# A change to a kernel

A Trainium2 kernel in raw Bass. Each change is traced through the code before it is run; then its result is given, and at the end why.

## The inputs

From the reference program:

~~~python
D_MODEL = 1024
BATCH = 1
SEQ = 512
DEPTH = 2
HEAD_DIM = 64
N_HEADS_A = 8
N_HEADS_B = 8
N_KV_HEADS_B = 2
DILATED_BRANCHES = ((128, 1), (512, 4), (2048, 16))
WINDOW_B = 128
REL_BUCKETS = 32
REL_MAX_DIST = 1024
N_REL_HEADS = N_HEADS_A + N_HEADS_B
D_ATTN_IN = (3 * N_HEADS_A + N_HEADS_B + 2 * N_KV_HEADS_B) * HEAD_DIM
D_ATTN_OUT = (N_HEADS_A + N_HEADS_B) * HEAD_DIM
RWKV_HEAD = 64
RWKV_HEADS = D_MODEL // RWKV_HEAD
DECAY_LORA = 64
AAA_LORA = 64
GATE_LORA = 128
D_FF = 4 * D_MODEL
N_ATTN_LAYERS = (DEPTH + 1) // 2
N_RWKV_LAYERS = DEPTH // 2
NORM_EPS = 1e-6
GN_EPS = 64e-5
NEG_INF = -1e30
F32 = jnp.float32
DEPTH_2 = 1
PLE_DIM = 256
S5_WIDTH = 512
S5_GROUP = 16
S5_GROUPS = S5_WIDTH // S5_GROUP
S5_STATE = 64
S5_DT_MIN = 1e-3
S5_DT_MAX = 1e-1
LRU_WIDTH = 1280
LRU_HEADS = 10
LRU_HEAD_DIM = LRU_WIDTH // LRU_HEADS
LRU_C = 8.0
CONV_WIDTH = 4
IN_COLS = 2 * S5_WIDTH + 2 * LRU_WIDTH + 2 * D_MODEL
_drawn_inputs = setup_inputs
def setup_inputs(seed=0):
    out = dict(first_inputs(seed))
    for name, value in second_inputs(seed + 1).items():
        if name != "x":
            out[name + "_2"] = value
    return out
def setup_inputs(seed=0):
    import zlib
    import numpy as np
    out = dict(_drawn_inputs(seed))
    spreads = {}
    factors = {'attn_sink': 8.0,
     'rk_gn_b': 4.613,
     'rk_w1': 5.709,
     'rk_w2': 6.013,
     's5_a_re_2': 64.0,
     's5_a_im_2': 37.576,
     's5_log_dt_2': 45.056,
     's5_b_re_2': 52.864,
     's5_b_im_2': 54.632,
     's5_c_re_2': 52.768,
     's5_c_im_2': 51.952,
     'conv_b_2': 5.697,
     'lru_b_a_2': 44.761,
     'lru_b_x_2': 8.0,
     'g_post_2': 2.849}
    for name, (base, spread) in spreads.items():
        noise = np.random.default_rng([zlib.crc32(name.encode()), seed]).standard_normal(out[name].shape)
        drawn = base * np.exp(spread * noise) if base else spread * noise
        out[name] = __import__('jax').numpy.asarray(drawn.astype(out[name].dtype))
    for name, factor in factors.items():
        out[name] = (out[name] * factor).astype(out[name].dtype)
    return out
~~~

## The kernel

This version passes the check below. Parts that the changes do not touch are left out, as marked.

~~~python
from contextlib import ExitStack
import numpy as np
import concourse.bass as bass
from concourse import mybir
P = 128
SEQ = 512
D = 1024
DT = D // P
FF = 4 * D
FT = FF // P
HEAD = 64
NORM_EPS = 1e-6
GN_EPS = 64e-5
NEG = -1e30
ARENA = 30800
# ... lines 16 to 24 left out
XT = S5W // P
LRUW = 1280
LT = LRUW // P
CONV = 4
# ... lines 29 to 36 left out
SINK_AT = 4
PAD = SEQ + 2
LPAD = SEQ + CONV - 1
F32 = mybir.dt.float32
F32R = mybir.dt.float32r
ALU = mybir.AluOpType
ACT = mybir.ActivationFunctionType
AX = mybir.AxisListType
DENSE = [
    ("qk", 13, DT), ("v", 5, DT), ("attn_out", DT, DT),
    ("up0a", FT // 2, DT), ("down0a", DT, FT // 2), ("up0b", FT // 2, DT), ("down0b", DT, FT // 2),
    ("r", DT, DT), ("lora_w", 1, DT), ("k", DT, DT), ("lora_a", 1, DT), ("lora_g", 2, DT), ("rv", DT, DT), ("o", DT, DT),
# ... lines 49 to 55 stand in the diff
    for name, n, k in DENSE:
        first_block[name], first_tile[name] = len(last_tile), tile
        units = n * k
        for b in range(-(-units // UPB)):
            last = min(units, (b + 1) * UPB) - 1
            last_tile.append(tile + last // k + 1)
            split += name in SPLIT
            split_count.append(split)
        tile += n
    return first_block, first_tile, last_tile, split_count
FIRST_BLOCK, FIRST_TILE, LAST_TILE, SPLIT_COUNT = plan()
SHAPE = {name: (n, k) for name, n, k in DENSE}
NBLOCKS = len(LAST_TILE)
IN_TILES = ([("s5x", x) for x in range(XT)] + [("lrux", x) for x in range(LT)] + [("gs", x) for x in range(DT)]
            + [("gl", x) for x in range(DT)] + [("s5g", x) for x in range(XT)] + [("lrug", x) for x in range(LT)])
IN_COLUMN = {"s5x": 0, "s5g": XT, "lrux": 2 * XT, "lrug": 2 * XT + LT, "gs": 2 * XT + 2 * LT, "gl": 2 * XT + 2 * LT + DT}
# ... lines 72 to 77 left out
GATED = 2 * DT + XT + LT
# ... lines 79 to 85 left out
for _name, _n in [("norm_g", 8 * DT), ("mu_prev", 6 * DT), ("mu_next", 6 * DT), ("k_k", DT), ("k_a", DT),
                  ("r_k", DT), ("gn_w", DT), ("gn_b", DT), ("w0", 2 * DT), ("a0", 2 * DT), ("g_pre", DT),
                  ("g_post", DT), ("a_re", ST), ("a_im", ST), ("log_dt", ST), ("s5_d", XT),
                  ("conv_w", CONV * LT), ("conv_b", LT), ("b_a", LT), ("b_x", LT), ("lam", LT),
# ... lines 90 to 141 left out
def program(nc, t, out):
    ctx = ExitStack()
    with ctx:
# ... lines 145 to 147 left out
        def sem(name):
            if name not in sems:
                sems[name] = ctx.enter_context(nc.semaphore(name))
            return sems[name]
        def rounded(name, buf, width, first=0, dtype=F32R):
            return nc.alloc_sbuf_tensor_at(name, [P, width], dtype, offset=nc.lookup_mloc(buf).addr + 4 * first)
        ring = sb("ring", RING * BLOCK)
        ring_lo = rounded("ring_lo", ring, RING * BLOCK)
# ... lines 156 to 158 left out
        u_lo = rounded("u_lo", u, DT * PAD)
# ... lines 160 to 164 left out
        der = sb("der", 6 * DT + DT + 8 * ST + 2 * LT)
        s5c = sb("s5c", ST * 2 * 32)
        arena = sb("arena", ARENA)
# ... lines 168 to 170 left out
        top = [0]
        def take(width):
            a = arena[:, top[0]:top[0] + width]
            top[0] += width
            assert top[0] <= ARENA, top[0]
            return a
        def take_rounded(name, width):
            take(width)
            return rounded(name, arena, width, top[0] - width)
        def take_parts(name, width):
            value, low = take(width), rounded(name + "_lo", arena, width, top[0] - width)
            return value, low, take_rounded(name + "_hi", width)
        def bank(b, width=SEQ):
            return ps[:, b * SEQ:b * SEQ + width]
        def tile(buf, i):
            return buf[:, bass.ts(i, SEQ)]
# ... lines 187 to 206 left out
        SP4, SP8 = 56 + 8 * ST, 56 + 8 * ST + LT
        def derived(at, n=1):
            return der[:, at:at + n]
        wbuf = take(DT * SEQ)
        stage0 = top[0]
        qT = take(DT * SEQ)
        kT = take(5 * SEQ)
        vtok = take(4 * 640)
        attnT = take(DT * SEQ)
        bias = [take(SINK_W) for _ in range(4)]
        s_sb = [take(SINK_AT + SEQ) for _ in range(4)]
        p_sb = [take(SINK_AT + SEQ) for _ in range(4)]
# ... lines 219 to 223 left out
        attnT_lo = rounded("attnT_lo", arena, DT * SEQ, bias0 - DT * SEQ)
        attnT_hi = rounded("attnT_hi", arena, DT * SEQ, top[0] - DT * SEQ)
        s5_in = arena[:, bias0:bias0 + ST * 64]
        s5_t = [arena[:, bias0 + ST * (64 + 32 * n):bias0 + ST * (96 + 32 * n)] for n in range(2)]
        tmp0 = bias0 + ST * 128
        top[0] = stage0
        mid, mid_lo, mid_hi = take_parts("mid", FT // 2 * SEQ)
        mlp_u_hi = take_rounded("mlp_u_hi", DT * SEQ)
        relu = [take(SEQ) for _ in range(2)]
        turn_a, turn_b = [take(SEQ) for _ in range(2)], [take(SEQ) for _ in range(2)]
        turn_cs = [take(2 * SEQ) for _ in range(2)]
        top[0] = stage0
        rT = wbuf
        kk = take(DT * SEQ)
        kTr = take(DT * SEQ)
        vTr = take(DT * SEQ)
        lo_w, lo_a = take(SEQ), take(SEQ)
        lo_g = [take(SEQ) for _ in range(2)]
        lora2 = take(6 * P)
        pair0 = top[0]
        mixb = [take(DT * SEQ) for _ in range(2)]
        top[0] = pair0
        ring_hi_values = rounded("ring_hi_values", ring_hi, RING * BLOCK, dtype=F32)
        of_u, of_ring, of_ring_hi = [[b[:, n * SEQ:(n + 1) * SEQ] for n in range(RING * BLOCK // SEQ)]
                                     for b in (u, ring, ring_hi_values)]
        over_mixes = [take(SEQ) for _ in range(2 * DT)]
        beside = [take(SEQ) for _ in range((ARENA - top[0]) // SEQ - 1)] + [rstd[:, :]]
# ... lines 251 to 260 left out
        o_sb, dev = beside[2:4], beside[4:6]
        st_p = [take(CH) for _ in range(2)]
        p_end = [[take(NCH) for _ in range(2)] for _ in range(2)]
        def over_pairs(body):
            def of_pair(i):
                return (lambda per, c=0: i * per + c) if 0 <= i < DT else None
            for i in range(DT):
                body(i % 2, of_pair(i), of_pair(i - 1), of_pair(i + 1))
        def pair_tile(buf, n):
            return buf[:, bass.ds(n(SEQ), SEQ)]
        def pair_col(name, n, d=0):
            return cols[:, bass.ds(n(1, COLS[name] + d * DT), 1)]
# ... lines 273 to 282 stand in the diff
        def s5_pair(j, part):
            at = s5_at + (j % 4 * 4 + 2 * part) * SEQ
            return arena[:, at:at + 2 * SEQ]
        table_at = s5_at + 16 * SEQ
        s5_table = [arena[:, table_at + n * 2 * SEQ:table_at + (n + 1) * 2 * SEQ] for n in range(2)]
        s5b = sq
        sgt = free0[0:2]
        conv = [lrux[:, x * LPAD + CONV - 1:(x + 1) * LPAD] for x in range(LT)]
        conv_sum = free0[6:8]
        lru_a = [u[:, n * SEQ:(n + 1) * SEQ] for n in range(DT)] + free0[6:8]
        rate = [tile(wbuf, n) for n in range(DT)] + [sq[:, n * SEQ:(n + 1) * SEQ] for n in range(2)]
        i_t, fb = free0[2:4], free0[4:6]
        pT = s5g[:, 0:2 * SEQ]
# ... lines 296 to 310 left out
        def tmp(n):
            return arena[:, tmp0 + n * ST:tmp0 + (n + 1) * ST]
        y_ready, y_taken = sem("y_ready"), sem("y_taken")
# ... lines 314 to 316 left out
        def _(sp):
# ... lines 318 to 353 left out
            stream(RING, FIRST_BLOCK["attn_out"] - 1)
# ... lines 355 to 363 left out
            stream(FIRST_BLOCK["attn_out"] - 1, FIRST_BLOCK["attn_out"] + RING)
# ... lines 365 to 368 left out
            stream(FIRST_BLOCK["attn_out"] + RING, FIRST_BLOCK["r"] + RING)
# ... lines 370 to 372 left out
            sp.wait_ge(y_ready, FIRST_TILE["r"])
            load_lora2(0)
            stream(FIRST_BLOCK["r"] + RING, FIRST_BLOCK["o"])
# ... lines 376 to 379 left out
            b0, t0 = FIRST_BLOCK["w_in"], FIRST_TILE["w_in"]
            stream(FIRST_BLOCK["o"], b0 + RING)
# ... lines 382 to 391 left out
            for n in range(RING, len(IN_TILES)):
# ... lines 393 to 395 left out
                sp.wait_ge(y_ready, LAST_TILE[b0 + n - RING])
                slot = (b0 + n) % RING
                sp.dma_start(ring[:, slot * BLOCK:(slot + 1) * BLOCK], t["wall"][b0 + n]).then_inc(landed[slot], 16)
            assert loads == ST
            stream(FIRST_BLOCK["lru"], NBLOCKS)
        @block.tensor
        def _(pe):
            def dense(name, rhs, steps=1, rhs_ready=None, after=None, lead=None, midway=None):
                n, k = SHAPE[name]
                per = n // steps
                b0, t0 = FIRST_BLOCK[name], FIRST_TILE[name]
                def product(i, j, x):
                    unit = j * k + x
                    b = b0 + unit // UPB
                    if unit % UPB == 0 or x == 0:
                        if name in SPLIT:
# ... lines 412 to 419 left out
                    if name in SPLIT:
# ... lines 421 to 426 left out
                def bank_free(i, j):
                    if t0 + j >= 2:
                        pe.wait_ge(y_taken, i * per + (t0 + j - 1))
                def step(i):
                    first = 0
                    if lead is not None:
                        first = LEAD
                        for x in range(k):
                            lead(x)
# ... lines 436 to 441 left out
                    for j in range(first, per):
                        bank_free(i, j)
                        for x in range(k):
                            if midway is not None and x == k // 2:
                                midway(j)
# ... lines 447 to 462 left out
            def tile_before(n):
                return lambda j: mean_square(n, j - 1) if j else None
# ... lines 465 to 479 left out
            dense("qk", lambda x: (tile(attn_u_hi, x), u_lo_tile(x)), lead=split_tile(0))
# ... lines 481 to 515 left out
            pe.wait_ge(y_taken, FIRST_TILE["qk"] + DT + 1)
            scores(0)
            t0, b0 = FIRST_TILE["v"], FIRST_BLOCK["qk"]
            for j in range(5):
                pe.wait_ge(y_taken, t0 + j - 1)
                first = SHAPE["qk"][0] * DT + j * DT
                b = b0 + first // UPB
# ... lines 523 to 534 left out
            pe.wait_ge(y_taken, FIRST_TILE["attn_out"])
# ... lines 536 to 545 left out
            dense("attn_out", lambda x: (tile(attnT_hi, x), tile(attnT_lo, x)),
                  rhs_ready=lambda j, x: pe.wait_ge(sem("attn_split"), 2 * (x % 4) + x // 4 + 1) if j == 0 else None,
                  midway=tile_before(1))
            mean_square(1, DT - 1)
            def mlp(n, first_norm):
                def up(part, **kw):
                    dense(f"up{n}{part}", lambda x: (tile(mlp_u_hi, x), u_lo_tile(x)), **kw)
                def down(half, **kw):
                    dense(f"down{n}{'ab'[half]}", lambda x: (tile(mid_hi, x), tile(mid_lo, x)), rhs_ready=lambda j, x: (
                        pe.wait_ge(sem("mid_split"), FT * n + FT // 2 * half + x + 1) if j == 0 else None), **kw)
                up("a", lead=split_tile(n + 1, first_norm))
                down(0, steps=4)
                up("b", steps=2)
                down(1, midway=tile_before(first_norm + 1))
# ... lines 560 to 590 left out
            for m, (name, _) in enumerate(MIXES):
# ... lines 592 to 598 left out
                if name in ("r", "k", "lora_g"):
                    dense(name, lambda x: tile(mixb[m % 2], x), lead=mix_ready)
                else:
                    dense(name, lambda x: tile(mixb[m % 2], x), rhs_ready=mix_once)
            pe.wait_ge(y_taken, FIRST_TILE["o"])
# ... lines 604 to 646 left out
            def pair(parity, n, prev, nxt):
                F = feats[parity]
# ... lines 649 to 682 left out
                        each_half(B[d], R[d]["TT"], R[d]["X"], l, 1 - d).then_inc(sem("dt_ready"), 1)
# ... lines 684 to 776 left out
            dense("o", lambda x: tile(rT, x), lead=last_outputs, midway=tiles_before)
# ... lines 778 to 781 left out
            def s5_in(p):
# ... lines 783 to 786 left out
                pe.wait_ge(y_taken, FIRST_TILE["w_in"] + p // 2 + 1)
# ... lines 788 to 813 left out
            dense("w_in", lambda x: (tile(in_u_hi, x), u_lo_tile(x)), lead=split_tile(3), after=s5_slot)
            t0, b0 = FIRST_TILE["lru"], FIRST_BLOCK["lru"]
            for n in range(2 * LT):
                pe.wait_ge(y_taken, t0 + n - 1)
                if n % UPB == 0:
                    b = b0 + n // UPB
                    pe.wait_ge(landed[b % RING], 16 * (b // RING + 1))
                at = ((b0 + n // UPB) % RING) * BLOCK + n % UPB * P
                pe.wait_ge(sem("conv_ready"), n // 2 + 1)
                nc.tensor.matmul(bank((t0 + n) % 2), ring[:, at:at + P], conv[n // 2], start=True, stop=True
                                 ).then_inc(y_ready, 1)
            dense("glu", lambda x: tile(s5x, x),
                  rhs_ready=lambda j, x: pe.wait_ge(sem("gelu_ready"), x + 1) if j == 0 else None)
            dense("w_bs", lambda x: tile(s5g, x),
# ... lines 828 to 840 stand in the diff
                if n % 2 == 0 and x >= 2:
                    act.wait_ge(sem("sq_used"), DT * n + x - 1)
                nc.scalar.activation(square_tile(n, x), src, ACT.Square).then_inc(sem("sq_ready"), 1)
            def split_high(b, i=0, step=0):
                slot = slice(b % RING * BLOCK, (b % RING + 1) * BLOCK)
                act.wait_ge(landed[b % RING], i * (16 * step // RING) + 16 * (b // RING + 1))
                nc.scalar.activation(ring_hi[:, slot], ring[:, slot], ACT.Copy).then_inc(sem("weights_high"), 1)
            def split_u_high(n, u_hi):
                for x in range(DT):
                    act.wait_ge(sem("normed"), normed_before(n) + x + 1)
                    nc.scalar.activation(tile(u_hi, x), u_tile(x), ACT.Copy).then_inc(sem("u_high"), 1)
# ... lines 852 to 858 left out
            def pre_norm(n):
                for x in range(DT):
                    if n == 0:
                        act.wait_ge(sem("x_loaded"), 16)
                    else:
                        act.wait_ge(sem("h_ready"), (n // 2 - 1) * DT + x + 1)
                    if n in FOLDED:
                        g = col("norm_g", n * DT + x)
                        nc.scalar.activation(tile(mlp_u_hi, x), tile(h, x), ACT.Copy, scale=g).then_inc(sem("u_high"), 1)
# ... lines 868 to 870 left out
            def take_out(name, n, dst=wbuf, splits=0, splits_next=False):
                for x in range(DT):
                    if splits_next and x >= DT - AHEAD:
                        split_high(FIRST_BLOCK[name] + x + AHEAD)
                    if splits and x + AHEAD < DT + splits:
                        split_high(FIRST_BLOCK[name] + x + AHEAD)
                    act.wait_ge(y_ready, FIRST_TILE[name] + x + 1)
                    squares(n, x, bank((FIRST_TILE[name] + x) % 2))
                    nc.scalar.activation(tile(dst, x), bank((FIRST_TILE[name] + x) % 2), ACT.Copy).then_inc(y_taken, 1)
                    if x == DT - 2:
                        load_root()
                root_mean(n)
            def take_tile(name, x, dst, func=ACT.Copy, **kw):
                act.wait_ge(y_ready, FIRST_TILE[name] + x + 1)
                nc.scalar.activation(dst, bank((FIRST_TILE[name] + x) % 2), func, **kw).then_inc(y_taken, 1)
# ... lines 886 to 891 left out
            for x in range(3, DT):
                squares(0, x, tile(h, x))
                if x < 3 + AHEAD + 1:
                    split_high(x - 3)
# ... lines 896 to 902 left out
            nc.scalar.activation(tmp(10)[:, 0:LT], tmp(9)[:, 0:LT], ACT.Exp, scale=-1.0).then_inc(sem("lam_exp"), 1)
            nc.scalar.activation(tmp(1), derived(TH_, ST), ACT.Sin).then_inc(sem("s5_exp"), 1)
            nc.scalar.activation(tmp(2), derived(TH_, ST), ACT.Sin, scale=0.5).then_inc(sem("s5_exp"), 1)
            for x in range(DT):
                if x:
                    split_high(x + AHEAD)
# ... lines 909 to 911 left out
                act.wait_ge(y_ready, FIRST_TILE["qk"] + x + 1)
                nc.scalar.activation(by_block(tile(qT, x))[:, :, ::-1], by_block(bank((FIRST_TILE["qk"] + x) % 2)), ACT.Copy,
                                     scale=float(HEAD) ** -0.5).then_inc(y_taken, 1)
            for x in range(5):
                split_high(DT + x + AHEAD)
                take_tile("qk", DT + x, tile(kT, x))
            for x in range(5):
                split_high(DT + 5 + x + AHEAD)
# ... lines 920 to 934 left out
            def turned(n):
# ... lines 936 to 938 left out
                nc.scalar.activation(pt_sb[n % 4][:, 0:key_width(n)], bank(4 + n % 2, key_width(n)), ACT.Copy
                                     ).then_inc(sem("pt_taken"), 1)
            def output_high(idx):
                act.wait_ge(sem("o_ready"), 4 * (idx + 1))
                nc.scalar.activation(by_block(tile(attnT_hi, idx // 2 + idx % 2 * 4)), head_output(idx), ACT.Copy
# ... lines 944 to 953 left out
            take_out("attn_out", 1, splits=AHEAD)
            def turn_table(j):
# ... lines 956 to 965 left out
                nc.scalar.activation(c, c, ACT.Copy, scale=-2.0, bias=1.0).then_inc(sem("table_step"), 1)
                act.wait_ge(sem("table_step"), 4 * j + 4)
                act.dma_start(tables_dram[j], cs).then_inc(sem(f"table_stored_{j % 2}"), 16)
            def mlp(n, first_norm):
                split_high(FIRST_BLOCK[f"up{n}a"] + AHEAD)
                pre_norm(first_norm)
                def positive(j, i=0):
                    t0 = FIRST_TILE[f"up{n}{'ab'[j // (FT // 2)]}"] + j % (FT // 2)
                    act.wait_ge(y_ready, i * 8 + (t0 + 1))
                    act.wait_ge(y_taken, i * 8 + (t0 - 1))
                    nc.scalar.activation(relu[j % 2], bank(t0 % 2), ACT.Relu).then_inc(sem("relu_ready"), 1)
                def mid_high(j, i=0):
                    act.wait_ge(sem("mid_ready"), i * 8 + (n * FT + j + 1))
                    at = bass.ds(i * (8 * SEQ) + j % (FT // 2) * SEQ, SEQ)
                    nc.scalar.activation(mid_hi[:, at], mid[:, at], ACT.Copy).then_inc(sem("mid_high"), 1)
                for half, part in enumerate("ab"):
                    b0 = FIRST_BLOCK[f"up{n}{part}"]
                    if half == 0:
                        for j in range(LEAD):
                            positive(j)
                        for j in range(FT // 2):
                            if j:
                                split_high(b0 + j + AHEAD)
# ... lines 989 to 991 left out
                    else:
                        with act.Fori(0, 2) as i:
                            for j in range(8):
                                split_high(b0 + j + AHEAD, i, 8)
                                positive(FT // 2 + j, i)
                                mid_high(FT // 2 + j, i)
                    t0, b0 = FIRST_TILE[f"down{n}{part}"], FIRST_BLOCK[f"down{n}{part}"]
                    for x in range(DT):
                        for b in range(b0 + 2 * x + AHEAD, b0 + 2 * x + 2 + AHEAD):
                            if half == 0 or n == 1 or b < b0 + 2 * DT:
                                split_high(b)
                        if half == 0:
                            act.wait_ge(y_ready, t0 + x + 1)
                            nc.scalar.activation(tile(wbuf, x), bank((t0 + x) % 2), ACT.Copy).then_inc(y_taken, 1)
# ... lines 1006 to 1008 left out
                        else:
                            act.wait_ge(y_taken, t0 + x + 1)
# ... lines 1011 to 1017 left out
            def mix_starts(m):
                name, c = MIXES[m]
                if m >= 2:
                    before = MIXES[m - 2][0]
                    act.wait_ge(y_ready, FIRST_TILE[before] + SHAPE[before][0])
                for x in range(DT):
# ... lines 1024 to 1026 left out
                    nc.scalar.activation(tile(mixb[m % 2], x), u_tile(x), ACT.Copy, scale=der[:, at:at + 1]
# ... lines 1028 to 1036 left out
            def feature(n, F, step, d, b=3):
                act.wait_ge(sem("z_ready"), n(6, 2 * step + d + 1))
                z = bank(4 * d + b)
                if step == 0:
                    nc.scalar.activation(F[d]["al"], z, ACT.Sigmoid, bias=pair_col("w0", n, d)
                                         ).then_inc(sem("z_taken"), 1)
                elif step == 1:
                    nc.scalar.activation(F[d]["be"], z, ACT.Sigmoid, bias=pair_col("a0", n, d)
                                         ).then_inc(sem("z_taken"), 1)
                else:
                    nc.scalar.activation(F[d]["g"], z, ACT.Copy).then_inc(sem("z_taken"), 1)
# ... lines 1048 to 1071 left out
            act.wait_ge(y_taken, FIRST_TILE["lora_g"])
            kk_square(0)
            kk_square(1)
            for x in range(2):
                take_tile("lora_g", x, lo_g[x], ACT.Sigmoid)
# ... lines 1077 to 1103 left out
            def taken(dst, src, name):
                nc.scalar.activation(dst, src, ACT.Copy).then_inc(sem(name), 1)
# ... lines 1106 to 1114 left out
            def pair(parity, n, prev, nxt):
                F, G = feats[parity], feats[1 - parity]
# ... lines 1117 to 1119 left out
                for l in range(1, LEVELS):
# ... lines 1121 to 1123 left out
                    if nxt and l <= 2:
                        features(nxt, G, l - 1, 0)
# ... lines 1126 to 1134 left out
                    if l == 5:
                        act.wait_ge(sem("scores_ready"), n(11, 11))
                        for e in range(2):
                            ins = nc.scalar.activation(of_head(v_u[e], e), of_head(bank(3), e), ACT.Copy)
                        ins.then_inc(sem("v_turned"), 1)
                    if nxt and l in (3, 4):
                        decays(nxt, G, l - 3)
                for j in range(NCH):
# ... lines 1143 to 1145 left out
                    for d in range(2):
                        c = j if d == 0 else NCH - 1 - j
                        act.wait_ge(sem("u_ready"), n(16, 2 * j + d + 1))
                        nc.scalar.activation(v_u[1][0:HEAD, c * CH:(c + 1) * CH], bank(4 * d, 2 * CH)[0:HEAD, CH:2 * CH], ACT.Copy
                                             ).then_inc(sem("u_taken_too"), 1)
                    if nxt and j in (5, 6):
                        if prev:
                            act.wait_ge(sem("dir_gated"), prev(2, 2))
                        feature(nxt, G, 2, j - 5, 1)
# ... lines 1155 to 1165 left out
            take_out("o", 5, kTr, splits_next=True)
            mlp(1, 6)
            split_high(FIRST_BLOCK["w_in"] + AHEAD)
            pre_norm(8)
            split_u_high(8, in_u_hi)
            t0 = FIRST_TILE["w_in"]
            for n, (name, x) in enumerate(IN_TILES):
                if 0 < n < len(IN_TILES) - AHEAD:
                    split_high(FIRST_BLOCK["w_in"] + n + AHEAD)
                act.wait_ge(y_ready, t0 + n + 1)
                src = bank((t0 + n) % 2)
                if name == "s5x":
                    nc.scalar.activation(tile(s5x, x), src, ACT.Copy).then_inc(y_taken, 1)
                elif name == "lrux":
                    nc.scalar.activation(lrux[:, x * LPAD + CONV - 1:(x + 1) * LPAD], src, ACT.Copy).then_inc(y_taken, 1)
                elif name in ("gs", "gl"):
                    nc.scalar.activation(tile(gs if name == "gs" else gl, x), src, ACT.Sigmoid).then_inc(y_taken, 1)
                else:
                    k = n - XT - LT - 2 * DT
                    if k == 0:
                        act.wait_ge(sem("s5_out"), S5_PAIRS)
                    if k >= 2:
                        act.wait_ge(y_taken, t0 + n - 1)
                    nc.scalar.activation(sgt[k % 2], src, ACT.Sigmoid).then_inc(sem("silu_sigmoid"), 1)
# ... lines 1190 to 1193 left out
            t0 = FIRST_TILE["lru"]
            act.wait_ge(y_taken, t0)
            act.wait_ge(sem("gelu_ready"), XT)
            for x in range(LT):
                act.wait_ge(y_ready, t0 + 2 * x + 1)
                nc.scalar.activation(rate[x], bank((t0 + 2 * x) % 2), ACT.Sigmoid, bias=col("b_a", x)).then_inc(y_taken, 1)
                act.wait_ge(y_ready, t0 + 2 * x + 2)
                if x >= 2:
                    act.wait_ge(sem("lru_in"), x - 1)
                nc.scalar.activation(i_t[x % 2], bank((t0 + 2 * x + 1) % 2), ACT.Sigmoid, bias=col("b_x", x)).then_inc(y_taken, 1)
            def decay_rates(first, end):
                for x in range(first, end):
                    act.wait_ge(y_taken, t0 + 2 * x + 1)
                    nc.scalar.activation(lru_a[x], rate[x], ACT.Exp, scale=der[:, SP8 + x:SP8 + x + 1]).then_inc(sem("a_ready"), 1)
                    act.wait_ge(sem("a_ready"), x + 1)
                    nc.scalar.activation(rate[x], rate[x], ACT.Tanh, scale=der[:, SP4 + x:SP4 + x + 1]).then_inc(sem("tanh_ready"), 1)
            def glu_gate(x):
                at = FIRST_TILE["glu"] + 2 * x
# ... lines 1212 to 1218 stand in the diff
            glu_gate(1)
            decay_rates(7, LT)
            glu_gate(2)
            glu_gate(3)
            for x in range(LT):
                act.wait_ge(sem("tanh_ready"), x + 1)
# ... lines 1225 to 1234 stand in the diff
                nc.scalar.activation(sgt[x % 2], bank((FIRST_TILE["gate"] + x) % 2), ACT.Sigmoid).then_inc(y_taken, 1)
            for x in range(DT):
                act.wait_ge(sem("final"), x + 1)
                act.dma_start(out[:, x * SEQ:(x + 1) * SEQ], tile(gl, x)).then_inc(sem("out_stored"), 16)
            act.wait_ge(sem("out_stored"), 16 * DT)
        @block.vector
        def _(dve):
            V_ = nc.vector
            steps = [0]
            def mark(ins):
                steps[0] += 1
# ... lines 1246 to 1256 left out
            def pre_norm(n, g, split=None, u_hi=None):
                inverse_root(n)
                for x in range(DT + 2):
                    if x < DT:
                        scaled(g, x, tile(h, x), u_tile(x))
                    if split is not None and x >= 2:
                        dve.wait_ge(sem("u_high"), split * DT + x - 1)
                        V_.tensor_tensor(u_lo_tile(x - 2), u_tile(x - 2), tile(u_hi, x - 2).bitcast(F32), ALU.subtract
                                         ).then_inc(sem("u_split"), 1)
            def post_norm(n, g, buf=wbuf, split=None):
                inverse_root(n)
                for x in range(DT + 2):
                    if x < DT:
                        scaled(g, x, tile(buf, x), tile(buf, x))
                    if 1 <= x <= DT:
                        dve.wait_ge(sem("normed"), normed_before(n) + x)
                        V_.tensor_tensor(tile(h, x - 1), tile(h, x - 1), tile(buf, x - 1), ALU.add
                                         ).then_inc(sem("h_ready"), 1)
                    if split is not None and x >= 2:
                        dve.wait_ge(sem("u_high"), split * DT + x - 1)
                        V_.scalar_tensor_tensor(out=u_lo_tile(x - 2), in0=tile(h, x - 2),
                                                scalar=col("norm_g", (n + 1) * DT + x - 2),
                                                in1=tile(mlp_u_hi, x - 2).bitcast(F32), op0=ALU.mult, op1=ALU.subtract
                                                ).then_inc(sem("u_split"), 1)
# ... lines 1281 to 1298 left out
            link(TT(derived(PHL, ST), tmp(4), derived(PHH, ST), ALU.subtract))
            lam, y, z, z2, acc = cs("lam", LT), tmp(10)[:, 0:LT], tmp(11)[:, 0:LT], tmp(12)[:, 0:LT], tmp(13)[:, 0:LT]
            STT(out=tmp(9)[:, 0:LT], in0=lam, scalar=-1.0, in1=lam, op0=ALU.mult, op1=ALU.max).then_inc(sem("lam_abs"), 1)
# ... lines 1302 to 1329 left out
            link(TT(tmp(6), tmp(6), tmp(7), ALU.subtract))
# ... lines 1331 to 1339 left out
            link(TT(cout[:, :, 0, :], ca, cb, ALU.subtract))
# ... lines 1341 to 1356 left out
            link(TS(der[:, SP4:SP4 + LT], z2, 4.0, None, ALU.mult))
            link(TS(der[:, SP8:SP8 + LT], z2, -8.0, None, ALU.mult))
# ... lines 1359 to 1385 left out
            def output_low(idx):
                at = idx // 2 + idx % 2 * 4
                dve.wait_ge(sem("attn_high"), idx + 1)
                TT(by_block(tile(attnT_lo, at)), head_output(idx), by_block(tile(attnT_hi, at).bitcast(F32)), ALU.subtract
# ... lines 1390 to 1398 left out
            post_norm(1, ("norm_g", DT), split=1)
            def phase(j):
# ... lines 1401 to 1406 left out
                link(TT(a, a, b, ALU.subtract))
                link(STT(out=a, in0=iota, scalar=der[:, PHL + j:PHL + j + 1], in1=a, op0=ALU.mult, op1=ALU.add))
                link(TS(b, a, ROUND, -ROUND, ALU.add, ALU.add))
                TT(a, a, b, ALU.subtract).then_inc(sem("s5_phase"), 1)
            def mlp(n, first_norm, g):
                def evacuate(part, j, i=0):
                    t0, done = FIRST_TILE[f"up{n}{part}"], n * FT + "ab".index(part) * FT // 2
                    at = bass.ds(i * (8 * SEQ) + j * SEQ, SEQ)
                    dve.wait_ge(sem("relu_ready"), i * 8 + (done + j + 1))
                    TT(mid[:, at], bank((t0 + j) % 2), relu[j % 2], ALU.mult).then_inc(y_taken, 1)
                def middle(part, j, i=0):
                    t0, done = FIRST_TILE[f"up{n}{part}"], n * FT + "ab".index(part) * FT // 2
                    at = bass.ds(i * (8 * SEQ) + j * SEQ, SEQ)
                    dve.wait_ge(y_taken, i * 8 + (t0 + j + 1))
                    TT(mid[:, at], mid[:, at], bank(6), ALU.mult).then_inc(sem("mid_ready"), 1)
                    dve.wait_ge(sem("mid_high"), i * 8 + (done + j + 1))
                    TT(mid_lo[:, at], mid[:, at], mid_hi[:, at].bitcast(F32), ALU.subtract).then_inc(sem("mid_split"), 1)
# ... lines 1424 to 1442 left out
                t0 = FIRST_TILE[f"down{n}b"]
                for x in range(DT):
                    dve.wait_ge(y_ready, t0 + x + 1)
                    TT(tile(wbuf, x), tile(wbuf, x), bank((t0 + x) % 2), ALU.add).then_inc(y_taken, 1)
                post_norm(first_norm + 1, ("norm_g", (g + 1) * DT))
# ... lines 1448 to 1476 left out
            def features(n, F, ends_at, step):
                for d in range(2):
# ... lines 1479 to 1484 left out
                    elif step == 1:
                        dve.wait_ge(sem("decay_scanned"), n(2, d + 1))
                        TT(r["al"], r["ro"], r["al"], ALU.subtract).then_inc(sem("decay_summed"), 1)
# ... lines 1488 to 1519 left out
            def pair(parity, n, prev, nxt):
                F, G = feats[parity], feats[1 - parity]
# ... lines 1522 to 1530 left out
                    placed("TT", 1, "level", d * LEVELS).then_inc(sem("tt_started"), 1)
# ... lines 1532 to 1534 left out
                for l in range(1, LEVELS):
# ... lines 1536 to 1544 left out
                    if nxt and l in (1, 2):
                        features(nxt, G, p_end[1 - parity], l - 1)
# ... lines 1547 to 1558 left out
                    if l == 4:
                        if prev:
                            out_scaled(prev, G)
                            dve.wait_ge(sem("with_bonus"), prev(2, 2))
                            out_gated(prev, G)
                        if nxt:
                            features(nxt, G, p_end[1 - parity], 2)
                for j in range(NCH):
# ... lines 1567 to 1595 left out
                    if nxt and 3 <= j < 6:
                        features(nxt, G, p_end[1 - parity], j)
# ... lines 1598 to 1603 left out
            post_norm(5, ("norm_g", 5 * DT), kTr, split=2)
            mlp(1, 6, 6)
            pre_norm(8, ("g_pre", 0), 3, in_u_hi)
            t0 = FIRST_TILE["w_in"]
            def convolve(x):
                def tap(n):
                    return lrux[:, x * LPAD + n:x * LPAD + n + SEQ]
                part = conv_sum[x % 2]
                dve.wait_ge(y_taken, t0 + XT + x + 1)
                link(TS(part, tap(0), col("conv_w", x), col("conv_b", x), ALU.mult, ALU.add))
                for n in range(1, CONV):
                    ins = STT(out=part if n < CONV - 1 else conv[x], in0=tap(n), scalar=col("conv_w", n * LT + x),
# ... lines 1616 to 1626 left out
            def s5_state(j):
# ... lines 1628 to 1641 left out
                link(TT(va[:, hi], va[:, hi], vb[:, lo], ALU.subtract))
# ... lines 1643 to 1653 left out
                    skip((p - 3) // 2)
            skip(XT - 1)
            dve.wait_ge(sem("conv_zeroed"), 1)
            first = XT + LT + 2 * DT
            for k in range(XT + LT):
                dst = tile(s5g, k) if k < XT else tile(lrug, k - XT)
                dve.wait_ge(sem("silu_sigmoid"), k + 1)
                if k == 0:
                    dve.wait_ge(y_taken, t0 + first)
                TT(dst, bank((t0 + first + k) % 2), sgt[k % 2], ALU.mult).then_inc(y_taken, 1)
                if k < LT:
                    convolve(k)
# ... lines 1666 to 1673 stand in the diff
            for x in range(LT):
                a, b = lru_a[x], fb[x % 2]
                dve.wait_ge(sem("root_ready"), x + 1)
                link(STT(out=b, in0=a, scalar=1.0, in1=rate[x], op0=ALU.add, op1=ALU.mult))
                dve.wait_ge(sem("lru_in"), x + 1)
                TT(b, b, conv[x], ALU.mult).then_inc(sem("lru_b"), 1)
                dve.wait_ge(sem("lru_b"), x + 1)
                link(V_.tensor_tensor_scan(rate[x], a, b, 0.0, ALU.mult, ALU.add))
                TT(tile(lrug, x), tile(lrug, x), rate[x], ALU.mult).then_inc(sem("lru_gated"), 1)
# ... lines 1683 to 1693 stand in the diff
                TT(tile(gl, x), tile(gl, x), sgt[x % 2], ALU.mult).then_inc(sem("gated"), 1)
        @block.gpsimd
        def _(pool):
            G = nc.gpsimd
            up = u[:, :].rearrange("p (t n) -> p t n", t=DT)
            G.memset(up[:, :, 0:1], 0.0).then_inc(sem("pads_zeroed"), 1)
            G.memset(up[:, :, PAD - 1:PAD], 0.0).then_inc(sem("pads_zeroed"), 1)
            def split_low(b, i=0, step=0):
                slot = slice(b % RING * BLOCK, (b % RING + 1) * BLOCK)
                pool.wait_ge(sem("weights_high"), i * step + SPLIT_COUNT[b])
                G.tensor_tensor(ring_lo[:, slot], ring[:, slot], ring_hi[:, slot].bitcast(F32), ALU.subtract
                                ).then_inc(sem("weights_split"), 1)
            def split_stream(first, end):
                assert (end - first) % RING == 0
                with pool.Fori(0, (end - first) // RING) as i:
                    for j in range(RING):
                        split_low(first + j, i, RING)
            for b in range(FIRST_BLOCK["attn_out"] + AHEAD):
                split_low(b)
            pool.wait_ge(sem("s5c_ready"), 1)
            for i in range(4):
                if i:
                    pool.wait_ge(sem("p_ready"), 16 * i)
                for r in range(4):
                    head = i + 4 * (r % 2)
                    G.tensor_copy(s_sb[r][:, SINK_AT - 1:SINK_AT], small[:, 24 + head:25 + head]).then_inc(sem("sink_placed"), 1)
            for b in range(FIRST_BLOCK["attn_out"] + AHEAD, FIRST_BLOCK["up0a"]):
                split_low(b)
            split_stream(FIRST_BLOCK["up0a"], FIRST_BLOCK["r"])
            def stage_v(n):
                G.tensor_copy(v_st, pair_tile(vTr, n)).then_inc(sem("v_staged"), 1)
            def features(n, F, step):
                for d in range(2):
                    r = F[d]
                    if step == 0:
                        pool.wait_ge(sem("kd_factor"), n(2, d + 1))
                        G.tensor_tensor(r["kd"], r["kd"], pair_tile(kTr, n), ALU.mult).then_inc(sem("kd_ready"), 1)
                        G.tensor_tensor(r["be"], r["be"], pair_tile(kk, n), ALU.mult).then_inc(sem("rate_kk"), 1)
                    else:
                        pool.wait_ge(sem("decays_ready"), n(6, 3 * (d + 1)))
                        pool.wait_ge(sem("rate_kk"), n(2, d + 1))
                        G.tensor_tensor(r["be"], r["be"], r["ka"], ALU.mult).then_inc(sem("be_ready"), 1)
                        pool.wait_ge(sem("be_ready"), n(2, d + 1))
                        pool.wait_ge(sem("kd_ready"), n(2, d + 1))
                        G.tensor_tensor(r["ka"], r["ka"], r["kd"], ALU.mult).then_inc(sem("features_p"), 1)
            def units(name, d):
                eye = const("eye", 0, CH).unsqueeze(1).to_broadcast([P, NCH, CH])
                G.tensor_copy(chunks(R[d][name]), eye).then_inc(sem("t_filled" if name == "T" else "tt_filled"), 1)
            def pair(parity, n, prev, nxt):
                def level_mask(l, d):
                    G.tensor_tensor(chunks(R[d]["LM"]), chunks(R[d]["L"]), mask("level", d * LEVELS + l), ALU.mult
# ... lines 1745 to 1767 left out
            pool.wait_ge(y_taken, FIRST_TILE["o"])
            stage_v(first)
            for name in ("TT", "T"):
                for d in range(2):
                    units(name, d)
            over_pairs(pair)
            split_stream(FIRST_BLOCK["up1a"], FIRST_BLOCK["w_in"])
            pool.wait_ge(y_ready, FIRST_TILE["w_in"])
            G.memset(lrux.rearrange("p (t n) -> p t n", t=LT)[:, :, 0:CONV - 1], 0.0).then_inc(sem("conv_zeroed"), 1)
            split_stream(FIRST_BLOCK["w_in"], FIRST_BLOCK["lru"])
            for x in range(LT):
                pool.wait_ge(y_taken, FIRST_TILE["lru"] + 2 * x + 2)
                G.tensor_tensor(conv[x], conv[x], i_t[x % 2], ALU.mult).then_inc(sem("lru_in"), 1)
# ... lines 1781 to 1786 stand in the diff
def units(w):
    k, n = w.shape
    return w.reshape(k // P, P, n // P, P).transpose(2, 0, 1, 3)
def columns(a):
    return np.ascontiguousarray(a.reshape(-1, P).T)
def tiles(a):
    return np.ascontiguousarray(a.reshape(-1, P, a.shape[1]).transpose(1, 0, 2).reshape(P, -1))
def lay_out(**inputs):
    a = {n: np.asarray(v) for n, v in inputs.items()}
    zeros = np.zeros
    wi, wo = a["attn_w_in"][0], a["attn_w_out"][0]
    na = 8 * HEAD
    order = np.concatenate([np.arange(HEAD) + HEAD * hd for pair in range(4) for hd in (pair, pair + 4)])
    qk = np.concatenate([wi[:, 0:na], wi[:, 3 * na:4 * na][:, order], wi[:, na:2 * na], wi[:, 4 * na:4 * na + P]], axis=1)
# ... lines 1801 to 1803 left out
    glu = a["w_glu_2"][0]
    glu = np.concatenate([glu[:, o + x * P:o + (x + 1) * P] for x in range(XT) for o in (S5W, 0)], axis=1)
    lru = np.stack([w[0, n] for n in range(LT) for w in (a["lru_w_a_2"], a["lru_w_x_2"])])[:, None]
    w_in = units(a["w_in_2"][0])
    parts = {"qk": units(qk), "v": units(v), "attn_out": units(wo),
             "lora_w": units(both(a["rk_w1"])), "lora_a": units(both(a["rk_a1"])), "lora_g": units(both(a["rk_g1"])),
             "r": units(a["rk_w_r"][0]), "k": units(a["rk_w_k"][0]), "rv": units(a["rk_w_v"][0]), "o": units(a["rk_w_o"][0]),
             "w_in": np.stack([w_in[IN_COLUMN[name] + x] for name, x in IN_TILES]), "glu": units(glu), "w_bs": units(a["w_bs_2"][0]), "lru": lru,
             "w_bl": units(a["w_bl_2"][0]), "w_out": units(a["w_out_2"][0]), "ple": units(a["w_ple_2"][0]),
             "gate": units(a["w_ple_gate_2"][0])}
    half = FF // 2
    for n in range(2):
        for part, at in (("a", slice(0, half)), ("b", slice(half, FF))):
            parts[f"up{n}{part}"], parts[f"down{n}{part}"] = units(a["mlp_w1"][n][:, at]), units(a["mlp_w2"][n][at])
    wall = zeros((NBLOCKS, P, UPB, P), np.float32)
    for name, n, k in DENSE:
        w = parts[name].reshape(n * k, P, P)
        for x in range(0, n * k, UPB):
            some = w[x:x + UPB]
            wall[FIRST_BLOCK[name] + x // UPB][:, 0:len(some)] = some.transpose(1, 0, 2)
# ... lines 1824 to 1831 left out
    fields = {"norm_g": a["norm_g"], "mu_prev": a["rk_mu_prev"], "mu_next": a["rk_mu_next"], "k_k": a["rk_k_k"],
              "k_a": a["rk_k_a"], "r_k": a["rk_r_k"], "gn_w": a["rk_gn_w"], "gn_b": a["rk_gn_b"], "w0": a["rk_w0"],
              "a0": a["rk_a0"], "g_pre": a["g_pre_2"], "g_post": a["g_post_2"], "a_re": a["s5_a_re_2"],
# ... lines 1835 to 1863 left out
~~~

## The check

Each version is built for the chip and then run in the instruction-level simulator with its race detector on. The run must end, and the outputs must be finite and agree with the reference within bounds. A version can fail by a data race, a semaphore race, a deadlock, NaN or inf, wrong values, a read of memory that it has not written, or a refusal by the build. The simulator fills memory that was never written with NaN and refuses most reads of bytes that still belong to an earlier tile. The race detector takes semaphore waits and drains, with what follows from them, as order. Queue order serves between TensorE's matmuls and transposes, except in the row-tile case below; on another engine it does not order a compute instruction's write after an earlier compute instruction's read, whatever the distance. It also counts as data races, when nothing orders them, two engines on one PSUM bank and 32-partition quadrant, reads included; two matmuls from different row tiles of one tiling mode into one bank and quadrant; and two Pool instructions in which different Q7 cores both read or both write the same 16 partitions, the cores being counted from each operand's start partition. A wait on an engine's compute instruction covers its earlier compute instructions. Most reads of SBUF or PSUM bytes last written under another tensor's name are refused, padding included.

## Change 1, to the kernel above

~~~diff
--- before.py
+++ after.py
@@ -49,7 +49,8 @@
     ("up1a", FT // 2, DT), ("down1a", DT, FT // 2), ("up1b", FT // 2, DT), ("down1b", DT, FT // 2),
     ("w_in", 2 * XT + 2 * LT + 2 * DT, DT), ("lru", 2 * LT, 1), ("glu", 2 * XT, XT), ("w_bs", DT, XT), ("w_bl", DT, LT), ("w_out", DT, DT), ("ple", DT, PLE // P), ("gate", DT, DT),
 ]
-SPLIT = {"qk", "v", "attn_out", "w_in", "up0a", "down0a", "up0b", "down0b", "up1a", "down1a", "up1b", "down1b"}
+SPLIT = {"qk", "v", "attn_out", "w_in", "up0a", "down0a", "up0b", "down0b", "up1a", "down1a", "up1b", "down1b",
+         "w_out", "ple", "gate"}
 def plan():
     first_block, first_tile, last_tile, split_count = {}, {}, [], []
     tile = split = 0
@@ -273,10 +274,13 @@
         top[0] = stage0
         in_u_hi = rounded("in_u_hi", arena, DT * SEQ)
         s5x = take(XT * SEQ)
+        gs_lo = rounded("gs_lo", arena, DT * SEQ, top[0])
         gs = take(DT * SEQ)
         gl = take(DT * SEQ)
+        late = arena[:, top[0]:top[0] + DT * SEQ]
         lrux = take(LT * LPAD)
         s5_at = top[0]
+        pT_lo, pT_hi = rounded("pT_lo", arena, 2 * SEQ, top[0]), rounded("pT_hi", arena, 2 * SEQ, top[0] + 2 * SEQ)
         s5g = take(XT * SEQ)
         lrug = take(LT * SEQ)
         free0 = [take(SEQ) for _ in range((ARENA - top[0]) // SEQ)]
@@ -828,13 +832,17 @@
                   rhs_ready=lambda j, x: pe.wait_ge(sem("s5_gated"), x + 1) if j == 0 else None)
             dense("w_bl", lambda x: tile(lrug, x),
                   rhs_ready=lambda j, x: pe.wait_ge(sem("lru_gated"), x + 1) if j == 0 else None)
-            dense("w_out", lambda x: tile(gs, x),
-                  rhs_ready=lambda j, x: pe.wait_ge(sem("merged"), x + 1) if j == 0 else None, midway=tile_before(9))
+            dense("w_out", lambda x: (tile(in_u_hi, x), tile(gs_lo, x)),
+                  rhs_ready=lambda j, x: pe.wait_ge(sem("merged_split"), x + 1) if j == 0 else None, midway=tile_before(9))
             mean_square(9, DT - 1)
-            pe.wait_ge(sem("p_loaded"), 16)
-            dense("ple", lambda x: pT[:, x * SEQ:(x + 1) * SEQ])
-            dense("gate", lambda x: tile(h, x),
-                  rhs_ready=lambda j, x: pe.wait_ge(sem("h_ready"), 4 * DT + x + 1) if j == 0 else None)
+            pe.wait_ge(sem("p_split"), 1)
+            dense("ple", lambda x: (tile(pT_hi, x), tile(pT_lo, x)))
+            def h_parts(x):
+                if x < DT - 2:
+                    pe.wait_ge(sem("h_split_pool"), x + 1)
+                else:
+                    pe.wait_ge(sem("h_split_dve"), x - DT + 3)
+            dense("gate", lambda x: (tile(in_u_hi, x), tile(gs_lo, x)), lead=h_parts)
         @block.scalar
         def _(act):
             def squares(n, x, src):
@@ -1212,7 +1220,7 @@
                 act.wait_ge(y_ready, at + 1)
                 if x >= 2:
                     act.wait_ge(sem("s5_gated"), x - 1)
-                nc.scalar.activation(sgt[x % 2], bank(at % 2), ACT.Sigmoid).then_inc(sem("glu_sigmoid"), 1)
+                nc.scalar.activation(sgt[x % 2], bank(at % 2), ACT.Sigmoid).then_inc(y_taken, 1)
             decay_rates(0, 4)
             glu_gate(0)
             decay_rates(4, 7)
@@ -1225,10 +1233,30 @@
                 nc.scalar.activation(rate[x], rate[x], ACT.Sqrt).then_inc(sem("root_ready"), 1)
             act.wait_ge(y_ready, FIRST_TILE["w_bl"])
             act.dma_start(pT, t["p"]).then_inc(sem("p_loaded"), 16)
-            take_out("w_out", 9)
+            b0 = FIRST_BLOCK["w_out"]
+            for x in range(DT):
+                if x == 4:
+                    act.wait_ge(sem("p_loaded"), 16)
+                    nc.scalar.activation(pT_hi[:, :], pT, ACT.Copy).then_inc(sem("p_high"), 1)
+                if x in (6, 7):
+                    split_high(b0 + x - 6)
+                act.wait_ge(sem("merged"), x + 1)
+                nc.scalar.activation(tile(in_u_hi, x), tile(gs, x), ACT.Copy).then_inc(sem("merged_high"), 1)
+            take_out("w_out", 9, late, splits=2)
+            b0 = FIRST_BLOCK["gate"]
             for x in range(DT):
                 take_tile("ple", x, tile(gl, x))
+                if x in (1, 3):
+                    split_high(b0 + x // 2)
             for x in range(DT):
+                act.wait_ge(sem("h_ready"), 4 * DT + x + 1)
+                nc.scalar.activation(tile(in_u_hi, x), tile(h, x), ACT.Copy).then_inc(sem("h_high"), 1)
+                if x == 3:
+                    split_high(b0 + 2)
+            split_high(b0 + 3)
+            for x in range(DT):
+                if x + 4 < DT:
+                    split_high(b0 + x + 4)
                 act.wait_ge(y_ready, FIRST_TILE["gate"] + x + 1)
                 if x >= 2:
                     act.wait_ge(sem("gated"), x - 1)
@@ -1666,8 +1694,8 @@
             t0 = FIRST_TILE["glu"]
             for x in range(XT):
                 dve.wait_ge(y_ready, t0 + 2 * x + 2)
-                dve.wait_ge(sem("glu_sigmoid"), x + 1)
-                TT(sgt[x % 2], bank((t0 + 2 * x + 1) % 2), sgt[x % 2], ALU.mult).then_inc(y_taken, 2)
+                dve.wait_ge(y_taken, t0 + 2 * x + 1)
+                TT(sgt[x % 2], bank((t0 + 2 * x + 1) % 2), sgt[x % 2], ALU.mult).then_inc(y_taken, 1)
                 dve.wait_ge(y_taken, t0 + 2 * x + 2)
                 TT(tile(s5g, x), tile(s5g, x), sgt[x % 2], ALU.mult).then_inc(sem("s5_gated"), 1)
             t0 = FIRST_TILE["w_bs"]
@@ -1683,11 +1711,21 @@
                 if x < DT:
                     dve.wait_ge(y_ready, t0 + x + 1)
                     TT(tile(gs, x), tile(gs, x), bank((t0 + x) % 2), ALU.mult).then_inc(y_taken, 1)
+            def merged_low(x):
+                dve.wait_ge(sem("merged_high"), x + 1)
+                TT(tile(gs_lo, x), tile(gs, x), tile(in_u_hi, x).bitcast(F32), ALU.subtract).then_inc(sem("merged_split"), 1)
             t0 = FIRST_TILE["w_bl"]
             for x in range(DT):
                 dve.wait_ge(y_ready, t0 + x + 1)
                 TT(tile(gl, x), tile(gl, x), bank((t0 + x) % 2), ALU.mult).then_inc(y_taken, 1)
-            post_norm(9, ("g_post", 0))
+                if x >= 2:
+                    merged_low(x - 2)
+            merged_low(DT - 2)
+            merged_low(DT - 1)
+            post_norm(9, ("g_post", 0), late)
+            for x in range(DT - 2, DT):
+                dve.wait_ge(sem("h_high"), x + 1)
+                TT(tile(gs_lo, x), tile(h, x), tile(in_u_hi, x).bitcast(F32), ALU.subtract).then_inc(sem("h_split_dve"), 1)
             t0 = FIRST_TILE["gate"]
             for x in range(DT):
                 dve.wait_ge(y_taken, t0 + x + 1)
@@ -1781,6 +1819,22 @@
             for x in range(DT):
                 pool.wait_ge(y_taken, FIRST_TILE["w_bl"] + x + 1)
                 G.tensor_tensor(tile(gs, x), tile(gs, x), tile(gl, x), ALU.add).then_inc(sem("merged"), 1)
+                if x == 3:
+                    pool.wait_ge(sem("p_high"), 1)
+                    G.tensor_tensor(pT_lo[:, :], pT, pT_hi[:, :].bitcast(F32), ALU.subtract).then_inc(sem("p_split"), 1)
+                if x >= 5 and x < DT - 1:
+                    split_low(FIRST_BLOCK["w_out"] + x - 5)
+            for x in range(2, DT + 2):
+                split_low(FIRST_BLOCK["w_out"] + x)
+            b0 = FIRST_BLOCK["gate"]
+            split_low(b0)
+            split_low(b0 + 1)
+            for x in range(DT - 2):
+                pool.wait_ge(sem("h_high"), x + 1)
+                G.tensor_tensor(tile(gs_lo, x), tile(h, x), tile(in_u_hi, x).bitcast(F32), ALU.subtract
+                                ).then_inc(sem("h_split_pool"), 1)
+            for x in range(2, DT):
+                split_low(b0 + x)
             for x in range(DT):
                 pool.wait_ge(sem("gated"), x + 1)
                 G.tensor_tensor(tile(gl, x), tile(gl, x), tile(h, x), ALU.add).then_inc(sem("final"), 1)
~~~

### Trace

1. The hunks, in order.
- SPLIT gains w_out, ple, gate. This moves `split_count` and the PE's split branch for those blocks.
- New views: `gs_lo` over gs under another name; `late` over lrux onward; `pT_lo`, `pT_hi` at the start of s5g.
- PE: w_out, ple and gate take (hi, lo) pairs and wait on `merged_split`, `p_split`, `h_split_pool`, `h_split_dve`.
- ACT: `glu_sigmoid` becomes a `y_taken` increment; there are new high copies of pT, merged gs, h, and blocks of w_out, ple, gate.
- DVE: glu waits on `y_taken`; `merged_low`; post_norm on `late`; two low parts of h.
- Pool: low part of pT, blocks w_out, ple, gate, and six low parts of h.

2. Block counts. UPB appears to be 8: 8 units for w_in with k = 8 gives one block per tile, as `wall[b0 + n]` and `LAST_TILE[b0 + n - RING]` use it. So w_out is 8 blocks, ple is 8·2/8 = 2 blocks, gate 8 blocks. DENSE order is w_out, ple, gate, so ple is at w_out+8 and w_out+9, and gate starts at w_out+10.

3. Does ACT split each block once and in order? Before the merge: x = 6, 7 gives w_out 0 and 1. `take_out(..., splits=2)` splits `FIRST_BLOCK + x + AHEAD` while x + AHEAD < DT + 2 = 10. If AHEAD is 2, x = 0..7 gives blocks 2..9, which are w_out 2..7 and ple 0, 1. AHEAD = 2 agrees with pre-loop splits x−3 for x = 3..5 (`x < 3 + AHEAD + 1`), giving blocks 0, 1, 2, followed by `split_high(x + AHEAD)` from x = 1, block 3. Gate: 0, 1 in the ple loop, 2 in the h loop and 3 right after it, 4..7 for x = 0..3. All 18 are in order.

4. Pool order: x = 5, 6 give w_out 0, 1; the loop 2..9 gives w_out 2..7 and ple; then gate 0, 1; six h parts; gate 2..7. Eighteen in order, so `SPLIT_COUNT` matches `weights_high` and `weights_split`.

5. Ring reuse: w_out, ple and gate reuse slots of ring, ring_hi and ring_lo. Does anything between overwrite ring_hi or ring_lo? Splitting block b in its slot needs earlier readers of that ring_hi slot finished. SP loads block b only after y_ready reaches `LAST_TILE[b − RING]`, and ACT waits on `landed`, so the old matmuls in that slot are complete. Unsplit blocks leave ring_hi alone. Split_low then waits on weights_high, which follows landed. An SP reload over a slot waits on y_ready past the matmuls that waited for the split. That closes it.

6. Ring depth against deadlock. w_out 0 must land before ACT's x = 6 copy. It needs tile `LAST_TILE[w_out − RING]`, a tile of w_bl. w_bl has 8·10 = 80 units, 10 blocks. ACT reaches this loop after `y_ready >= FIRST_TILE["w_bl"]`, and merged 7 requires w_bl tile 6 taken. If RING is 4, w_out 0 needs w_bl block 6, last unit 55, last tile 5, y_ready tile 6 of w_bl. w_out 1 needs block 7, unit 63, tile 6. These come from PE and DVE. DVE's w_bl evacuation at x runs merged_low(x−2), which needs merged_high x−1.

7. Walk the cycle: DVE at x = 7 evacuates before merged_low(5); at x = 6 it does merged_low(4), which needs ACT copy 4. Copy 4 follows the pT copy and merged 5, satisfied by tile 4. At x = 7 DVE evacuates tile 7, then merged_low(5) needs copy 5, and copy 5 needs merged 6 from tile 5. Copy 6 follows split w_out 0, which needs only PE up to about tile 5 or 6; those matmuls need tiles 4 and 5 taken. Copy 7 follows split w_out 1, needing tile 6, which needs tile 4 taken. All were earlier in DVE. Even at a tile more, DVE only blocks at merged_low(5) after tile 7 is taken. No cycle.

8. Pool in that stretch: at x = 3 it waits p_high, which ACT issues at its x = 4 before waiting merged 5. Copies 0..3 need merged 1..4, and merged 4 (Pool x = 3) is issued just before the wait. At Pool x = 5, split_low(w_out 0) needs ACT's split at x = 6, before merged 7; ACT copy 5 needs merged 6, given before split_low at x = 5. At x = 6, block 1 is split by ACT at x = 7, after copy 6, which needs merged 7, issued at Pool x = 6 before split_low. It closes; it is tight but ordered.

9. `in_u_hi` reuse: its last readers are w_in matmuls, long done; ACT waited y_ready at FIRST_TILE["w_bl"]. Old writes are ACT's own, read by PE and DVE. DVE's u_lo reads of in_u_hi precede u_split, which w_in's matmuls awaited. For gate, ACT overwrites in_u_hi tile x after h_ready 4·DT + x + 1; h_ready follows DVE post_norm, after inverse_root(9), after every w_out product through mean_square. DVE's merged_low reads precede. Closed.

10. `gs_lo` over gs: rounded is given `top[0]` before `take(gs)`, so the bytes are gs's, under a different tensor name. merged_low writes gs_lo[x] in place over gs[x] on DVE: one instruction reading gs and writing the same addresses elementwise, same offsets. Other readers of gs tile x: DVE's own `w_bs` product (before Pool's add), Pool's merged add (complete, merged_high follows it), ACT's copy (merged_high x+1). PE reads under gs_lo after merged_split. Later h lows from Pool and DVE into gs_lo: PE's w_out reads are done before h_ready. Is gs read afterwards under arena? ple and gate use gl. Fine.

11. `late` spans lrux: DT·512 = 4096 columns; lrux is 10·515 = 5150 columns, so late lies inside lrux and does not touch s5g. Last readers of lrux: conv[x] in DVE's `TT(b, b, conv[x])` before lru_gated, and Pool's lru_in; PE's lru matmuls earlier. ACT writes late after w_out's y_ready, so after lru_gated. Its name is arena, the name of lrux. post_norm reads `late`, writes it; the scaled helper is as for wbuf. take_out writes dst from the bank via ACT, as before.

12. pT is `s5g[:, 0:1024]` in arena. pT_lo is a rounded tensor over s5g columns 0..1023, the same bytes as pT, and pT_hi over 1024..2047; s5g is 4·512 = 2048 wide, so hi ends at its end. The DMA into pT waits y_ready at FIRST_TILE["w_bl"], when all w_bs readers of s5g are done, and pT_hi's bytes are free then too. Pool writes pT_lo in place after p_high. PE reads after p_split. Does Pool see the DMA? p_high follows ACT's wait on p_loaded, so yes.

13. glu semaphore. Before: y_taken +2 by DVE per pair. Now ACT gives +1 at tile at, DVE waits t0 + 2x + 1 and gives +1. ACT's activation waits y_ready at + 1, not y_taken. Is y_taken a single sequential count? For x = 0, ACT increments from t0 to t0 + 1; must y_taken have all earlier ones, t0, at that time? Tile at's matmul waits y_taken ≥ at − 1, so tile at − 1 may not yet be taken. For x ≥ 1, tile at − 1 is DVE's from pair x − 1, and ACT has `s5_gated x − 1` only, ordering pair x − 2. So ACT's +1 for tile at and DVE's +1 for tile at − 1 can be unordered.

14. Can a wait be met by the wrong one? x = 1: y_taken = t0 + 1 after ACT's first. PE tile 2 needs y_taken ≥ t0 + 1, met after ACT's tile 0; tile 2 and its y_ready can complete while DVE has not taken tile 1. ACT, glu_gate(1), sees y_ready t0 + 3 and increments to t0 + 2. Waiters on t0 + 2: DVE's `dve.wait_ge(y_taken, t0 + 2x + 2)` for x = 0, meant for its own TT, and PE's bank_free of tile 3, meant for bank of tile 1. Either increment can meet them. Between glu_gate(0) and glu_gate(1) ACT runs `decay_rates(4, 7)`, but that waits only on y_taken of lru, and gives DVE nothing to wait for. Before the change y_taken moved by one engine here, by +2, so this freedom is new.

15. Does a preceding ACT instruction order it? glu_gate(2) and (3) are consecutive: x = 3 waits s5_gated 2, pair 1, while tile 6 follows tile 4's taking only, and DVE's pair 2 may be open. PE could reach tile 6: bank_free needs t0 + 5, ACT's tile 4. ACT then increments to t0 + 6 while DVE's tile 5 increment is unordered with it. DVE's wait t0 + 6 and PE's tile 7 wait t0 + 6 can be met by either. The line in glu_gate between its first line and the y_ready wait, the hunk's header context, begins at 1212 `act.wait_ge(y_ready, at + 1)`, with only `if x >= 2` after; `at` is printed directly before. No line is hidden there.

16. At two other places ACT and DVE hand over `y_taken` with explicit waits: `dve.wait_ge(y_taken, t0 + first)` and, before the lru tiles, `act.wait_ge(y_taken, t0)`. At the handover gate to ACT's own lines none is removed. glu_gate lacks one.

17. Weighing: storage reuse, split counts and the merge's wait order close. The glu increments of y_taken from two engines are not ordered against each other, and waits for t0 + 2x + 2 can be met by either. The forecast is a semaphore race in glu, ahead of any data consequence such as PE overwriting the bank of an untaken tile, which follows from the same hole.

Verdict before the run: it fails with a semaphore race (chance of passing: 12 in 100).

### Result

The version was refused by the build.

~~~text
AssertionError: SBUF tensor pT_lo_60 offset=183768 not aligned to 32
  line 1915, in kernel: program(nc, t, out)
  line 283, in program: pT_lo, pT_hi = rounded("pT_lo", arena, 2 * SEQ, top[0]), rounded("pT_hi", arena, 2 * SEQ, top[0] + 2 * SEQ)
  line 154, in rounded: return nc.alloc_sbuf_tensor_at(name, [P, width], dtype, offset=nc.lookup_mloc(buf).addr + 4 * first)
~~~

## Trying a fix

The message puts `pT_lo` at byte 183768, which is 24 past a multiple of 32. The change set this off with `rounded("pT_lo", arena, 2 * SEQ, top[0])`: `top[0]` follows `lrux`, whose LT * LPAD = 5150 columns are 20600 bytes, also 24 past a multiple. `pT_hi` lies 4096 bytes later and has the same slip; `gs_lo` lies before `lrux` and is aligned. A repair must start `s5g` on a multiple of eight columns. Padding after `lrux` moves `pT`, both views and `s5_at` together, while shifting only the views would run `pT_hi` into `lrug`. Behind the refusal stands the race of steps 13 to 16: in `glu_gate`, ACT may increment `y_taken` before DVE has taken the previous tile. ACT needs a wait for `at`.

~~~diff
--- before.py
+++ after.py
@@ -280,4 +280,5 @@
         late = arena[:, top[0]:top[0] + DT * SEQ]
         lrux = take(LT * LPAD)
+        take(-LT * LPAD % 8)
         s5_at = top[0]
         pT_lo, pT_hi = rounded("pT_lo", arena, 2 * SEQ, top[0]), rounded("pT_hi", arena, 2 * SEQ, top[0] + 2 * SEQ)
@@ -1221,4 +1222,5 @@
                 if x >= 2:
                     act.wait_ge(sem("s5_gated"), x - 1)
+                act.wait_ge(y_taken, at)
                 nc.scalar.activation(sgt[x % 2], bank(at % 2), ACT.Sigmoid).then_inc(y_taken, 1)
             decay_rates(0, 4)
~~~

Two columns bring the offset to 183776, a multiple of 32. The arena then has 4144 columns left for `free0`, still eight tiles, and the S5 tables move with them. The new wait makes each glu increment follow all earlier ones; DVE's previous pair needs only an earlier ACT gate, so no cycle arises. The remaining risk lies in left-out lines: a hidden fixed offset, LEAD or RING in the new splits, or bounds of the values. Chance of passing: 73 in 100.

The patched version passed the check.

The run confirms that the build accepts the offsets and that the patched version, not run on a chip, passes. Starting `s5g` on a multiple of eight columns is one repair and not, as said above, a must: the rule binds only the named views, which could also have been placed on other free, aligned columns. The patch cures both faults. Neither hunk was tested alone, so the race and its wait are argued from the code. It gives up two spare columns and the overlap of ACT's next glu sigmoid with DVE's previous product. For x >= 2 the kept `s5_gated` wait adds no order beyond the new one.

## Why change 1 failed

The build's message gives the first rule: a tensor placed at a fixed SBUF offset must start on a multiple of the allocator's alignment, 32 bytes here. Before the change, the printed views at `s5_at` were plain slices of `arena`, which allocate nothing.

The second rule is that, with increments all of 1 as in glu here, an increment a wait does not count must be ordered after that wait or after the increments it counts. DVE alone raised `y_taken` in glu before, by 2 for each pair.

On a chip. The build refuses this version, so no program exists and nothing reaches a chip.

The trace in hindsight. Step 12 went wrong. It took `pT_lo` to cover "s5g columns 0..1023" and checked only overlap and order, assuming that any column of `arena` may start a new named tensor. `rounded` ends in `nc.alloc_sbuf_tensor_at`, an allocation at a byte offset, and step 11 had already computed the width of `lrux` that breaks the alignment.

Step 13 left the case x = 0 open. It closes, because the printed `lru` tiles are all taken by ACT, the engine that then takes the first `glu` tile.

Step 9 called the `w_in` matmuls the last readers of `in_u_hi` and its old writes ACT's own. By the printed takes `in_u_hi` covers `wbuf`, where `rate` keeps eight tiles, and DVE both reads these and writes them in `V_.tensor_tensor_scan(rate[x], a, b, 0.0, ALU.mult, ALU.add)`. The step still closes, since those accesses end with the instructions that raise `lru_gated`, and the first `w_bl` tile is complete, and a merged copy possible, only after all ten of them.

Step 7 said that the matmuls of `w_bl` tiles 5 and 6 need tiles 4 and 5 taken. By `bank_free` they need only tiles 3 and 4, so its conclusion holds. Step 14 said that `decay_rates(4, 7)` waits only on `y_taken`. It also waits on `a_ready`, which ACT raises itself, so this adds no order with DVE.

The verdict named a semaphore race, but the build stopped earlier, so the race of steps 13 to 15 was never run. The code bears it out for x ≥ 1: `act.wait_ge(sem("s5_gated"), x - 1)` runs only for x ≥ 2 and covers pairs only up to x − 2. The patched version does not have it, since `act.wait_ge(y_taken, at)` makes ACT's increment follow DVE's for the tile before.

To carry over. When a change adds a named tensor at a computed offset inside an arena, work out the byte offset modulo the allocator's alignment (32 here), especially after a buffer whose width is not a multiple of 8 fp32 columns. When it lets a second engine raise a shared count, check that each hand-over between the engines is ordered, and add a wait where no existing one orders it.
